# Fox value projection reworked: 512-column hi/lo matmuls into two PSUM banks, joined on the Vector engine, with the second pair of Fox score banks moved

A Trainium2 kernel in raw Bass, reviewed for correctness before it was run.

## The reference

~~~python
import jax, jax.numpy as jnp
from jax import lax
import numpy as np
D_MODEL = 2048
BATCH = 1
SEQ = 256
DEPTH = 1
CHUNK = 64
HEAD_DIM = 64
N_HEADS_SWA = 16
N_KV_SWA = 4
N_HEADS_FOX = 16
WINDOW = 128
WINDOW_CHUNKS = WINDOW // CHUNK
Q_BLOCK = 128
ROPE_THETA = 10000.0
D_FF = 5632
CONV_W = 3
EPS = 1e-5
NEG_INF = -1e30
MIX_WIDTH = (N_HEADS_SWA + N_HEADS_FOX) * HEAD_DIM
SWA_Q = N_HEADS_SWA * HEAD_DIM
SWA_KV = N_KV_SWA * HEAD_DIM
FOX_W = N_HEADS_FOX * HEAD_DIM
IN_SPLITS = (SWA_Q, SWA_KV, SWA_KV, FOX_W, FOX_W, FOX_W, N_HEADS_FOX)
IN_WIDTH = SWA_Q + 2 * SWA_KV + 3 * FOX_W + N_HEADS_FOX
kernel_name = "hymba_swa_sink_fox_convffn"
def rms_norm(x, g):
    xf = x.astype(jnp.float32)
    y = xf * lax.rsqrt(jnp.mean(xf * xf, axis=-1, keepdims=True) + EPS)
    return (y * g.astype(jnp.float32)).astype(x.dtype)
def rope(x, pos):
    half = HEAD_DIM // 2
    inv_freq = 1.0 / (ROPE_THETA ** (jnp.arange(half, dtype=jnp.float32) * (2.0 / HEAD_DIM)))
    ang = pos.astype(jnp.float32)[:, None] * inv_freq[None, :]
    cos = jnp.cos(ang)[None, :, None, :]
    sin = jnp.sin(ang)[None, :, None, :]
    xf = x.astype(jnp.float32)
    x1, x2 = xf[..., :half], xf[..., half:]
    out = jnp.concatenate([x1 * cos - x2 * sin, x2 * cos + x1 * sin], axis=-1)
    return out.astype(x.dtype)
def swa_sink_attention(q, k, v, sinks):
    B, S = q.shape[0], q.shape[1]
    NC = S // CHUNK
    G = N_HEADS_SWA // N_KV_SWA
    qc = q.reshape(B, NC, CHUNK, N_KV_SWA, G, HEAD_DIM)
    kc = k.reshape(B, NC, CHUNK, N_KV_SWA, HEAD_DIM)
    vc = v.reshape(B, NC, CHUNK, N_KV_SWA, HEAD_DIM)
    def shift_chunks(a, j):
        return jnp.pad(a, ((0, 0), (j, 0), (0, 0), (0, 0), (0, 0)))[:, :NC]
    shifts = list(range(WINDOW_CHUNKS - 1, -1, -1))
    kb = jnp.concatenate([shift_chunks(kc, j) for j in shifts], axis=2)
    vb = jnp.concatenate([shift_chunks(vc, j) for j in shifts], axis=2)
    key_shift = jnp.asarray(np.repeat(np.array(shifts), CHUNK))
    valid = jnp.arange(NC)[:, None] >= key_shift[None, :]
    scale = 1.0 / float(np.sqrt(HEAD_DIM))
    s = jnp.einsum('bnqhgd,bnkhd->bnhgqk', qc, kb).astype(jnp.float32) * scale
    s = jnp.where(valid[None, :, None, None, None, :], s, NEG_INF)
    sink = sinks.astype(jnp.float32).reshape(N_KV_SWA, G)[None, None, :, :, None, None]
    m = jnp.maximum(jnp.max(s, axis=-1, keepdims=True), sink)
    p = jnp.exp(s - m)
    denom = jnp.sum(p, axis=-1, keepdims=True) + jnp.exp(sink - m)
    w = (p / denom).astype(v.dtype)
    o = jnp.einsum('bnhgqk,bnkhd->bnqhgd', w, vb)
    return o.reshape(B, S, N_HEADS_SWA * HEAD_DIM)
def forgetting_attention(q, k, v, log_f):
    B, S = q.shape[0], q.shape[1]
    NB = S // Q_BLOCK
    F = jnp.cumsum(log_f, axis=1).transpose(0, 2, 1)
    kt = k.transpose(0, 2, 1, 3)
    vt = v.transpose(0, 2, 1, 3)
    qb = q.reshape(B, NB, Q_BLOCK, N_HEADS_FOX, HEAD_DIM).transpose(1, 0, 3, 2, 4)
    Fq = F.reshape(B, N_HEADS_FOX, NB, Q_BLOCK).transpose(2, 0, 1, 3)
    key_pos = jnp.arange(S)
    scale = 1.0 / float(np.sqrt(HEAD_DIM))
    def block(args):
        qi, Fqi, i = args
        s = jnp.einsum('bhqd,bhkd->bhqk', qi, kt).astype(jnp.float32) * scale
        s = s + Fqi[..., None] - F[:, :, None, :]
        qpos = i * Q_BLOCK + jnp.arange(Q_BLOCK)
        mask = key_pos[None, :] <= qpos[:, None]
        s = jnp.where(mask[None, None], s, NEG_INF)
        p = jax.nn.softmax(s, axis=-1).astype(vt.dtype)
        return jnp.einsum('bhqk,bhkd->bhqd', p, vt)
    out = lax.map(block, (qb, Fq, jnp.arange(NB)))
    return out.transpose(1, 0, 3, 2, 4).reshape(B, S, N_HEADS_FOX * HEAD_DIM)
def conv_gated_ffn(h, w_up, conv_w, conv_b, w_down):
    S = h.shape[1]
    u = h @ w_up
    up = jnp.pad(u, ((0, 0), (CONV_W - 1, 0), (0, 0)))
    c = conv_b + sum(up[:, j:j + S] * conv_w[j] for j in range(CONV_W))
    gate, val = c[..., :D_FF], c[..., D_FF:]
    return (jax.nn.silu(gate) * val) @ w_down
def setup_inputs(seed: int = 0) -> dict:
    key = jax.random.key(seed)
    ks = jax.random.split(key, 14)
    f32 = jnp.float32
    x = jax.random.normal(ks[0], (BATCH, SEQ, D_MODEL), f32)
    norm_mix = 1.0 + 0.02 * jax.random.normal(ks[1], (DEPTH, D_MODEL), f32)
    w_in = jax.random.normal(ks[2], (DEPTH, D_MODEL, IN_WIDTH), f32) * D_MODEL ** -0.5
    sinks = 0.5 * jax.random.normal(ks[3], (DEPTH, N_HEADS_SWA), f32)
    b_f = jax.random.uniform(ks[4], (DEPTH, N_HEADS_FOX), f32, 1.0, 5.0)
    w_o = jax.random.normal(ks[5], (DEPTH, MIX_WIDTH, D_MODEL), f32) * MIX_WIDTH ** -0.5
    norm_ffn = 1.0 + 0.02 * jax.random.normal(ks[6], (DEPTH, D_MODEL), f32)
    w_up = jax.random.normal(ks[7], (DEPTH, D_MODEL, 2 * D_FF), f32) * D_MODEL ** -0.5
    conv_w = jax.random.normal(ks[8], (DEPTH, CONV_W, 2 * D_FF), f32) * CONV_W ** -0.5
    conv_b = 0.01 * jax.random.normal(ks[9], (DEPTH, 2 * D_FF), f32)
    w_down = jax.random.normal(ks[10], (DEPTH, D_FF, D_MODEL), f32) * D_FF ** -0.5
    norm_final = 1.0 + 0.02 * jax.random.normal(ks[11], (D_MODEL,), f32)
    return {"x": x, "norm_mix": norm_mix, "w_in": w_in, "sinks": sinks, "b_f": b_f,
            "w_o": w_o, "norm_ffn": norm_ffn, "w_up": w_up, "conv_w": conv_w,
            "conv_b": conv_b, "w_down": w_down, "norm_final": norm_final}
def reference(x, norm_mix, w_in, sinks, b_f, w_o, norm_ffn, w_up, conv_w, conv_b, w_down, norm_final):
    B, S = x.shape[0], x.shape[1]
    pos = jnp.arange(S)
    split_at = [int(v) for v in np.cumsum(IN_SPLITS)[:-1]]
    for l in range(DEPTH):
        h = rms_norm(x, norm_mix[l])
        proj = h @ w_in[l]
        qa, ka, va, qf, kf, vf, f_logit = jnp.split(proj, split_at, axis=-1)
        qa = rope(qa.reshape(B, S, N_HEADS_SWA, HEAD_DIM), pos)
        ka = rope(ka.reshape(B, S, N_KV_SWA, HEAD_DIM), pos)
        va = va.reshape(B, S, N_KV_SWA, HEAD_DIM)
        out_a = swa_sink_attention(qa, ka, va, sinks[l])
        qf = qf.reshape(B, S, N_HEADS_FOX, HEAD_DIM)
        kf = kf.reshape(B, S, N_HEADS_FOX, HEAD_DIM)
        vf = vf.reshape(B, S, N_HEADS_FOX, HEAD_DIM)
        log_f = jax.nn.log_sigmoid(f_logit.astype(jnp.float32) + b_f[l].astype(jnp.float32))
        out_b = forgetting_attention(qf, kf, vf, log_f)
        mixed = jnp.concatenate([out_a, out_b], axis=-1)
        x = x + mixed @ w_o[l]
        h = rms_norm(x, norm_ffn[l])
        x = x + conv_gated_ffn(h, w_up[l], conv_w[l], conv_b[l], w_down[l])
    return rms_norm(x, norm_final)
_drawn_inputs = setup_inputs
def setup_inputs(seed=0):
    import zlib
    import numpy as np
    out = dict(_drawn_inputs(seed))
    spreads = {}
    factors = {'norm_mix': 5.78, 'sinks': 8.0, 'norm_ffn': 3.85, 'conv_b': 8.0, 'norm_final': 2.909}
    for name, (base, spread) in spreads.items():
        noise = np.random.default_rng([zlib.crc32(name.encode()), seed]).standard_normal(out[name].shape)
        drawn = base * np.exp(spread * noise) if base else spread * noise
        out[name] = __import__('jax').numpy.asarray(drawn.astype(out[name].dtype))
    for name, factor in factors.items():
        out[name] = (out[name] * factor).astype(out[name].dtype)
    return out
~~~

## The kernel before

This version passed the check below.

Parts that the change does not touch are left out, as marked.

~~~python
import numpy as np
import concourse.bass as bass
from concourse import mybir
from contextlib import ExitStack
F32 = mybir.dt.float32
R32 = mybir.dt.float32r
ALU = mybir.AluOpType
ACT = mybir.ActivationFunctionType
AX = mybir.AxisListType
P = 128
D = 2048
S = 256
KB = D // P
MT = S // P
HD = 64
NKV = 4
NH = 16
F = 5632
FB = F // P
EPS = 1e-5
QSCALE = HD ** -0.5
COL_QA, COL_KA, COL_VA = 0, 1024, 1280
COL_QF, COL_KF, COL_VF, COL_F = 1536, 2560, 3584, 4608
RING = 4
WARM = 8
WARM_AGAIN = 6
LEAD = 3
TILE = 1024
VA_COLS = 256 + NH
SLOT = 4 * VA_COLS
QUADS = 4
UP_STEPS = FB // 2
QUAD_STEPS = 8
UP_DVE_STEPS = 8
GROUPS = D // 512
DOWN_TILES = FB // 2
T_KA = 4
T_QUAD = 8
QUAD_TILES = 16
T_WO = T_QUAD + QUADS * QUAD_TILES
PAIRS = KB // 2
T_UP = T_WO + GROUPS * PAIRS
UP_TILES = 8
T_DOWN = T_UP + UP_STEPS * UP_TILES
OUT_CUTS = (0, 512, 1024, 1536, D)
UP_SPLITS = [[], [4], [5], [6], [], [8], [9], [10]]
LAST = RING
T_END = T_DOWN + GROUPS * DOWN_TILES
WO_ORDER = [(0, 0), (0, 1), (0, 2), (0, 4), (0, 5), (0, 6), (1, 0), (1, 1), (0, 3), (0, 7),
            (1, 2), (1, 4), (1, 5), (1, 6), (1, 3), (1, 7)] + [(n, p) for n in (2, 3) for p in range(PAIRS)]
WO_LAST = [max(s for s, (g, _) in enumerate(WO_ORDER) if g == n) for n in range(GROUPS)]
WO_FIRST = [min(s for s, (g, _) in enumerate(WO_ORDER) if g == n) for n in range(GROUPS)]
NEXT = QUAD_TILES
PE_SCORES = 13
SOFTMAX = 14
DVE_NORM_A = 15
ACT_EXP = {15: 0, NEXT: 1}
DVE_NORM = {NEXT: 0, NEXT + 1: 1}
TURN_A = NEXT + 1
TURN = {NEXT + 2: 0, NEXT + 3: 1}
PE_VALUES = NEXT + 4
EVACUATE = NEXT + 5
BIAS_SLOTS = [6, 9, 10, 11]
X_TURN_AFTER = 1
class Steps:
    def __init__(self, eng, sem):
        self.eng, self.sem, self.base, self.k, self.i, self.per = eng, sem, 0, 0, 0, 0
    def loop(self, i, first, per):
        self.base, self.k = self.base + self.k - first * per, 0
        self.i, self.per = i, per
    def end(self, passes_end):
        assert self.k == self.per, f"steps per pass: {self.k}"
        self.base, self.k, self.i, self.per = self.base + passes_end * self.per, 0, 0, 0
    def done(self, ins):
        ins.then_inc(self.sem, 1)
        self.k += 1
    def wait(self):
        self.eng.wait_ge(self.sem, self.i * self.per + (self.base + self.k))
class Sbuf:
    def __init__(self, nc):
# ... lines 81 to 84 left out
        return t
def program(nc, x, norm_mix, w_in, sinks, b_f, w_o, norm_ffn, w_up, conv_w, conv_b, w_down, norm_final,
            ident_c, tri_c, mask_b_c, cos_c, sin_c, out):
    ctx = ExitStack()
    with ctx:
        sbuf = Sbuf(nc)
        sb = sbuf.place
        def ps(name, shape):
            return ctx.enter_context(nc.psum_tensor(name, shape, F32))
        def sem(name):
            return ctx.enter_context(nc.semaphore(name))
        raw = sb("raw", [P, RING, SLOT])
        hi = sb("hi", [P, RING, SLOT], R32)
        lo = sb("lo", [P, RING, SLOT], R32)
        nat = sb("nat", [P, MT, D])
        act_at = sbuf.cursor
        act_split = sb("act_split", [P, 2, KB, S], R32)
        act_hi, act_lo = act_split[:, 0], act_split[:, 1]
        ident = sb("ident", [P, P])
        ones = sb("ones", [P, P])
        cst = sb("cst", [P, 384])
        r2b = sb("r2b", [P, S])
        small = sb("small", [P, 96])
        region = sbuf.cursor
        g_hi = sb("g_hi", [P, FB, S], R32)
        g_lo = sb("g_lo", [P, FB, S], R32)
# ... lines 111 to 159 left out
        assert sbuf.cursor <= nc.sbuf_usable_end
        sbuf.cursor = act_at
        gfin = sb("gfin", [P, D])
        sq_out = sb("sq_out", [P, MT, 512])
        z_gain = sb("z_gain", [P, MT, 512])
        pj = ps("pj", [P, 4, 512])
        sc_ps = ps("sc_ps", [P, 2, 512])
        tr_ps = ps("tr_ps", [P, 2, 512])
        x_six = [pj[:, 2], sc_ps[:, 0], sc_ps[:, 1], tr_ps[:, 1], tr_ps[:, 0], pj[:, 3]]
        x_banks = [x_six[c % 6] for c in range(KB)]
        wo_banks = [(sc_ps[:, 0], sc_ps[:, 1]), (pj[:, 1], pj[:, 2])]
        yt_banks = (pj[:, 3], pj[:, 0])
        fox_banks = [(tr_ps[:, 0], tr_ps[:, 1]), (pj[:, 3], pj[:, 0])]
        up_banks = [[tr_ps[:, 0], tr_ps[:, 1]], [pj[:, 0], pj[:, 1]]]
        d_w = [sem(f"d_w{i}") for i in range(RING)]
        d_x = [sem(f"d_x{i}") for i in range(4)]
        d_bias = [sem(f"d_bias{i}") for i in range(4)]
        d_id, d_nrm, d_cnv, d_cst, d_tab, d_gf, d_out = (sem(n) for n in (
            "d_id", "d_nrm", "d_cnv", "d_cst", "d_tab", "d_gf", "d_out"))
        hi_done, lo_done, mm_done = sem("hi_done"), sem("lo_done"), sem("mm_done")
        hi_part, lo_part = sem("hi_part"), sem("lo_part")
        act_step, dve_step, pool_step = sem("act_step"), sem("dve_step"), sem("pool_step")
        cst_t, cst_c = sem("cst_t"), sem("cst_c")
        x_t, xhi, xlo = sem("x_t"), sem("xhi"), sem("xlo")
        half_s, kq_s, evac_d, evac_a = sem("half_s"), sem("kq_s"), sem("evac_d"), sem("evac_a")
        ones_s = sem("ones_s")
        rms1_root, rms1_done, diag_done, rms1_ps, r1b_done = (sem(n) for n in (
            "rms1_root", "rms1_done", "diag_done", "rms1_ps", "r1b_done"))
        f_abs, f_ln, nlf_s, fcum_ps, fcum_s, nft_ps, nft_s, nft_out, bias_s = (sem(n) for n in (
            "f_abs", "f_ln", "nlf_s", "fcum_ps", "fcum_s", "nft_ps", "nft_s", "nft_out",
            "bias_s"))
        tri_s, kta_s, swap_s, krope_s, nsink_s, quad_s, fq_s = (sem(n) for n in (
            "tri_s", "kta_s", "swap_s", "krope_s", "nsink_s", "quad_s", "fq_s"))
        va_s, never_s, sa_s, sf_s, maxa_s, expa_s, read_s, negmax_s, exp_s, proba_s, prob_s = (sem(n) for n in (
            "va_s", "never_s", "sa_s", "sf_s", "maxa_s", "expa_s", "read_s", "negmax_s", "exp_s", "proba_s", "prob_s"))
        pt_ps, pt_s, pv_s, mixhi_s, mixlo_s = (sem(n) for n in ("pt_ps", "pt_s", "pv_s", "mixhi_s", "mixlo_s"))
        y_s, yt_ps, yhi_s, ylo_s, ysq_s, y2_tot, y2_root, r2_s, diag2_s, r2_ps, r2b_s = (sem(n) for n in (
# ... lines 197 to 201 left out
        nft_dram = nc.dram_tensor("nft_dram", (NH, S), F32).ap()
# ... lines 203 to 205 left out
        wdn = w_down[0].rearrange("(t c p) n -> t p c n", p=P, c=2)
        def narrow(t, slot):
            return t[:, slot, 0:TILE].rearrange("p (c n) -> p c n", c=4)
        def wide(t, slot):
            return t[:, slot, 0:TILE].rearrange("p (c n) -> p c n", c=2)
        def with_gates(t, slot):
            return t[:, slot].rearrange("p (c n) -> p c n", c=4)
        flat = prob[:]
# ... lines 214 to 238 left out
        def _(sp):
# ... lines 240 to 243 left out
            for c in range(4):
                load_x(c)
                sp.dma_start(with_gates(raw, c)[:, :, 0:256], win[c][:, :, COL_VA:COL_VA + 256]).then_inc(d_w[c], 16)
                sp.dma_start(with_gates(raw, c)[:, :, 256:VA_COLS], win[c][:, :, COL_F:COL_F + NH]).then_inc(d_w[c], 16)
            def load(t, slot, dst, src):
                sp.wait_ge(lo_done, t - (RING - 1))
                sp.dma_start(dst, src).then_inc(d_w[slot], 16)
            def load_unit(t, w, col, kts=range(4)):
                for k, kt in enumerate(kts):
                    load(t + k, k, narrow(raw, k), w[kt][:, :, bass.ds(col, 256)])
            load_unit(T_KA, win, COL_KA, range(2))
            for dst, src in ((cos_t[:], cos_c), (sin_t[:], sin_c), (tri_f[:], tri_c), (mask_b[:], mask_b_c)):
                sp.dma_start(dst, src).then_inc(d_tab, 16)
            for k in range(2, 4):
                load(T_KA + k, k, narrow(raw, k), win[k][:, :, COL_KA:COL_KA + 256])
# ... lines 259 to 283 left out
        def _(pool):
            pool.memset(ones[:], 1.0).then_inc(ones_s, 1)
            for j in range(3):
                pool.dma_start(rows[0:2 * FB, 1 + j], conv_w[0, j].rearrange("(b p) -> b p", p=P)).then_inc(d_cnv, 16)
            pool.dma_start(rows[0:2 * FB, 4], conv_b.rearrange("a (b p) -> (a b) p", p=P)).then_inc(d_cnv, 16)
            for dst, src in ((nsink[:, 0], sinks[0].partition_broadcast(P)), (nsink[:, 1], sinks[0].partition_broadcast(P)), (bf_b[:], b_f[0].partition_broadcast(P))):
                pool.dma_start(dst, src).then_inc(d_cst, 16)
            for c in range(4):
                pool.wait_ge(d_x[c], 32)
            pool.wait_ge(evac_a, 1)
            pool.wait_ge(va_s, 2)
            pool.wait_ge(nlf_s, 2)
# ... lines 296 to 318 left out
        def _(act):
            act.dma_start(ident[:], ident_c).then_inc(d_id, 16)
            act.dma_start(rows[0:KB, 0], norm_mix.rearrange("a (b p) -> (a b) p", p=P)).then_inc(d_nrm, 16)
            act.dma_start(rows[KB:2 * KB, 0], norm_ffn.rearrange("a (b p) -> (a b) p", p=P)).then_inc(d_nrm, 16)
            st = Steps(act, act_step)
            def split_hi(t, slot):
                act.wait_ge(d_w[slot], (t - slot) * (16 // RING) + 32)
                act.wait_ge(mm_done, t - (RING - 1))
                act.activation(hi[:, slot, 0:TILE], raw[:, slot, 0:TILE], ACT.Copy).then_inc(hi_done, 1)
            def split_hi_part(t, c):
                act.wait_ge(d_w[t], 32)
                ins = act.activation(with_gates(hi, t)[:, c], with_gates(raw, t)[:, c], ACT.Copy)
                ins.then_inc(hi_done if c == 3 else hi_part, 1)
            act.wait_ge(cst_t, 1)
            act.activation(cst[:, 0:2 * KB], pj[:, 3, 0:2 * KB], ACT.Copy).then_inc(cst_c, 1)
            act.wait_ge(cst_c, 1)
            for c in range(KB):
                act.wait_ge(x_t, c // 2 + 1)
                act.activation(act_hi[:, c], x_banks[c][:, 0:S], ACT.Copy,
                               scale=g1[:, c:c + 1]).then_inc(xhi, 1)
                if c % 2 == 1:
                    split_hi_part(c // 4, c % 4 - 1)
                    split_hi_part(c // 4, c % 4)
            def rope_swap(scale):
                part = rope_a[:].rearrange("p a n -> p (a n)")
                for o in range(0, P, 32):
                    i = o ^ 32
                    ins = act.activation(swap[o:o + 32].rearrange("p a n -> p (a n)"), part[i:i + 32], ACT.Copy, scale=scale)
                ins.then_inc(swap_s, 1)
            def cross_half(pair, dst):
                act.activation(dst[:], pj[:, 2 * pair:2 * pair + 2, S:2 * S], ACT.Copy).then_inc(half_s, 1)
            def values(bank, dst):
                act.activation(dst[:, 0], bank[:, 0:S], ACT.Copy, scale=r1c[:, 0:1])
                act.activation(dst[:, 1], bank[:, S:2 * S], ACT.Copy, scale=r1c[:, 1:2]).then_inc(evac_a, 1)
            for c in range(4):
                act.wait_ge(d_x[c], 32)
            for m in range(MT):
                split_hi(4 + m, m)
                if m > 0:
                    st.wait()
                st.done(act.activation(flat[:, 0:D], nat[:, m, :], ACT.Square, accum_out=ss1[:, m:m + 1]))
            split_hi(6, 2)
            act.wait_ge(pad_s, 1)
            st.wait()
            act.activation(root1, ss1, ACT.Sqrt, bias=eps, scale=1.0 / D).then_inc(rms1_root, 1)
            for s in range(4):
                split_hi(T_KA + s + LEAD, (s + LEAD) % RING)
                if s == 0:
                    act.wait_ge(rms1_done, 1)
                    act.wait_ge(mm_done, 4)
                    for m in range(MT):
                        ins = act.activation(va[:, 2 * m], pj[:, m, 0:256], ACT.Copy, scale=r1c[:, m:m + 1])
                    ins.then_inc(evac_a, 1)
                if s == 1:
                    act.wait_ge(evac_a, 1)
                    act.activation(va[0:64, 1], va[64:128, 0], ACT.Copy).then_inc(va_s, 1)
                    act.activation(va[64:128, 1], va[0:64, 2], ACT.Copy).then_inc(va_s, 1)
                if s == 2:
                    act.wait_ge(f_abs, 1)
# ... lines 378 to 380 left out
                    act.wait_ge(rms1_ps, 1)
                    act.activation(r1b[:], sc_ps[:, 0, 0:S], ACT.Copy).then_inc(r1b_done, 1)
                if s == 3:
                    act.wait_ge(mm_done, T_KA + 4)
                    cross_half(1, rope_a)
            def attention(s, q):
# ... lines 387 to 401 left out
                if s == TURN_A:
                    act.wait_ge(pt_ps, q * 3 + 1)
                    act.activation(prob_t[:, 0:1024].rearrange("p (h n) -> p h n", h=2), tr_ps[:], ACT.Copy).then_inc(pt_s, 1)
                if s in TURN:
                    p = TURN[s]
                    act.wait_ge(pt_ps, q * 3 + (p + 2))
                    act.activation(turned_f[:, p], tr_ps[:, :, 0:384], ACT.Copy).then_inc(pt_s, 1)
                if s == EVACUATE:
                    for n, chunk in enumerate((0, 8)):
                        act.wait_ge(pv_s, q * 2 + (n + 1))
                        act.activation(mix_hi[:, bass.ds(q * 2 + chunk, 2), :].rearrange("p a n -> p (a n)"), tr_ps[:, n],
                                       ACT.Copy).then_inc(mixhi_s, 1)
            def quad(j, attend):
                for s in range(QUAD_TILES):
# ... lines 416 to 436 left out
                    elif s == 2:
                        act.wait_ge(krope_s, 1)
                        for h in range(2):
                            for e in range(2):
                                act.activation(kta[h * 64:h * 64 + 64, e::2, :], qa[e * 64:e * 64 + 64],
                                               ACT.Copy).then_inc(kta_s, 1)
                    elif s == 1:
                        act.wait_ge(fcum_ps, 1)
                        act.activation(fcum[:].rearrange("p a n -> p (a n)"), tr_ps[:, 0, 0:MT * NH], ACT.Copy,
                                       scale=-1.0).then_inc(fcum_s, 1)
                        act.wait_ge(nft_ps, 1)
                        act.activation(nft[:], sc_ps[0:NH, 1, 0:S], ACT.Copy).then_inc(nft_s, 1)
                        act.wait_ge(cst_t, 2)
                        act.activation(cst[:, 2 * KB:384], tr_ps[:, 1, 128:480], ACT.Copy).then_inc(cst_c, 1)
                    elif s == 3:
                        act.activation(small[:, 24:25], eps, ACT.Exp)
                    attention(s, j)
                    if s == 15:
                        act.wait_ge(mm_done, j * QUAD_TILES + (T_QUAD + 16))
                        values(pj[:, 2], vf)
            quad(0, False)
            with act.Fori(1, QUADS) as j:
                quad(j, True)
            def y_squares(n):
                if n > 0:
                    act.wait_ge(ysq_s, MT * n)
                for m in range(MT):
                    act.wait_ge(y_s, 2 * n + m + 1)
                    act.activation(ysq[:, m], nat[:, m, n * 512:(n + 1) * 512], ACT.Square,
                                   accum_out=ss2[:, m, n:n + 1]).then_inc(ysq_s, 1)
            def y_hi(n):
                for b in range(4):
# ... lines 469 to 471 left out
                    act.activation(act_hi[:, k], yt_banks[b // 2][:, (b % 2) * S:(b % 2 + 1) * S], ACT.Copy,
                                   scale=g2[:, k:k + 1]).then_inc(yhi_s, 1)
            for s, (n, pair) in enumerate(WO_ORDER):
                split_hi(T_WO + s + LEAD, (s + LEAD) % RING)
# ... lines 476 to 478 left out
                if s - 1 in WO_LAST:
                    y_hi(WO_LAST.index(s - 1))
            def up_step(i, first):
                for s in range(UP_TILES):
                    for t in [LEAD] if first and s == 0 else UP_SPLITS[s]:
# ... lines 484 to 486 left out
                    if first and s == 1:
                        act.wait_ge(y2_tot, 1)
                        act.activation(root2, tot2, ACT.Sqrt, bias=eps, scale=1.0 / D).then_inc(y2_root, 1)
                    if first and s == 3:
                        act.wait_ge(r2_ps, 1)
                        act.activation(r2b[:], pj[:, 2, 0:S], ACT.Copy).then_inc(r2b_s, 1)
                    if s in (3, 7):
                        v = s // 4
                        act.wait_ge(mm_done, i * UP_TILES + (T_UP + s + 1))
                        for b in range(2):
                            act.activation(up_r[:, b], up_banks[v][b][:, S:2 * S], ACT.Copy).then_inc(upr_s, 1)
                        split_hi(i * UP_TILES + (T_UP + s + RING), s % RING)
                        for b in range(2):
                            act.wait_ge(u_s, i * 4 + (2 * v + b + 1))
                            act.activation(conv_o[:, v, b], ub[:, v, b, 2:S + 2], ACT.Identity,
                                           scale=tap(2, i * 2 + (b + v * FB)), bias=tap(3, i * 2 + (b + v * FB))).then_inc(c0_s, 1)
                    if s == 5:
                        act.wait_ge(conv_s, i * 4 + 2)
# ... lines 505 to 507 left out
                    if s == 7:
                        for b in range(2):
                            act.wait_ge(gated_s, i * 2 + (b + 1))
                            act.activation(g_hi[:, bass.ds(i * 2 + b, 1), :].rearrange("p a n -> p (a n)"), silu[:, b],
                                           ACT.Copy).then_inc(ghi_s, 1)
            up_step(0, True)
            with act.Fori(1, UP_STEPS) as i:
# ... lines 515 to 543 left out
        def _(dve):
# ... lines 545 to 580 left out
            def join_halves(pair, dst, n):
                dve.wait_ge(half_s, n)
                dve.tensor_tensor(dst[:], dst[:], pj[:, 2 * pair:2 * pair + 2, 0:S], ALU.add).then_inc(evac_d, 1)
                dve.wait_ge(evac_d, n)
            def rope(dst, scale):
                st.done(dve.scalar_tensor_tensor(rope_a[:], rope_a[:], scale,
                                                 cos_r[:].unsqueeze(1).broadcast_to([P, 2, S]), ALU.mult, ALU.mult))
# ... lines 588 to 590 left out
            for s in range(4):
                split_lo(T_KA + s + LEAD, (s + LEAD) % RING)
                if s == 1:
                    dve.wait_ge(evac_a, 1)
                    for m in range(MT):
                        st.done(dve.scalar_tensor_tensor(fg[:, 0, m], pj[:, m, 256:VA_COLS], r1c[:, m:m + 1],
                                                         bf_b[:], ALU.mult, ALU.add))
                    st.wait()
                    dve.scalar_tensor_tensor(fg[:, 1], fg[:, 0], -1.0, fg[:, 0], ALU.mult, ALU.max).then_inc(f_abs, 1)
                    st.done(dve.tensor_scalar(fg[:, 4], fg[:, 0], 0.0, None, ALU.min))
                if s == 2:
# ... lines 602 to 614 left out
            def attention(s, q):
# ... lines 616 to 624 left out
                for p in range(2) if s == SOFTMAX else ():
# ... lines 626 to 629 left out
                    for t, (c0, c1) in enumerate(((0, 128), (128, 384))):
                        for h in range(2):
                            i = 2 * p + h
                            ins = dve.scalar_tensor_tensor(prob_f[:, p, h, c0:c1], fox_banks[p][h][:, c0:c1],
                                                           fq[:, t, i:i + 1], bias[:, i, c0:c1], ALU.add, ALU.add)
                    ins.then_inc(read_s, 1)
                    dve.wait_ge(read_s, q * 2 + (p + 1))
                    for t, (c0, c1) in enumerate(((0, 128), (128, 384))):
                        ins = dve.tensor_reduce(stat_f[:, p, 0, 2 * t:2 * t + 2], prob_f[:, p, :, c0:c1], AX.X, ALU.max,
                                                negate=True)
                    ins.then_inc(negmax_s, 1)
                if s == DVE_NORM_A:
# ... lines 642 to 646 left out
                    dve.tensor_tensor(prob_a, prob_a, stat_a[:, 4].unsqueeze(2).broadcast_to([P, 8, P]),
                                      ALU.mult).then_inc(proba_s, 1)
                if s in DVE_NORM:
                    p = DVE_NORM[s]
                    dve.wait_ge(exp_s, q * 2 + (p + 1))
                    st.done(dve.reciprocal(stat_f[:, p, 2], stat_f[:, p, 1]))
                    st.wait()
                    for t, (c0, c1) in enumerate(((0, 128), (128, 384))):
                        pr = prob_f[:, p, :, c0:c1]
                        ins = dve.tensor_tensor(pr, pr, stat_f[:, p, 2, 2 * t:2 * t + 2].unsqueeze(2).broadcast_to([P, 2, c1 - c0]),
                                                ALU.mult)
                    ins.then_inc(prob_s, 1)
                if s == EVACUATE:
                    for n, chunk in enumerate((0, 8)):
                        dve.wait_ge(mixhi_s, q * 2 + (n + 1))
                        mh = mix_hi[:, bass.ds(q * 2 + chunk, 2), :].rearrange("p a n -> p (a n)").bitcast(F32)
                        dve.tensor_tensor(mix_lo[:, bass.ds(q * 2 + chunk, 2), :].rearrange("p a n -> p (a n)"), tr_ps[:, n], mh,
                                          ALU.subtract).then_inc(mixlo_s, 1)
            def quad(j, attend):
                for s in range(QUAD_TILES):
                    if s in (8, 12):
                        pair, dst, scale = (1, kf, 1.0) if s == 8 else (0, qf, QSCALE)
                        join_halves(pair, dst, j * 3 + (3 if s == 8 else 4))
                        dve.scalar_tensor_tensor(dst[:], dst[:], scale, r1b[:].unsqueeze(1).broadcast_to([P, 2, S]), ALU.mult,
                                                 ALU.mult).then_inc(kq_s, 1)
                    split_lo(j * QUAD_TILES + (T_QUAD + s + LEAD), (s + LEAD) % RING)
                    if s == 4:
# ... lines 674 to 688 left out
                    elif s in BIAS_SLOTS:
# ... lines 690 to 693 left out
                        dve.tensor_tensor(kb[:, :, 0:P], kb[:, :, P:2 * P], mask, ALU.add)
                        dve.tensor_tensor(kb[:, :, 2 * P:384], kb[:, :, 2 * P:384], mask, ALU.add).then_inc(bias_s, 1)
                    attention(s, j)
            quad(0, False)
# ... lines 698 to 701 left out
            def make_y(n):
                for m in range(MT):
                    cols = nat[:, m, n * 512:(n + 1) * 512]
                    dve.tensor_tensor(cols, wo_banks[n % 2][m], cols, ALU.add).then_inc(y_s, 1)
            def y_lo(n):
                for b in range(4):
# ... lines 708 to 713 left out
            for s, (n, pair) in enumerate(WO_ORDER):
# ... lines 715 to 719 left out
                if s - 1 in WO_LAST:
                    y_lo(WO_LAST.index(s - 1))
            def up_step(i, first):
                if not first:
                    st.loop(i, 1, UP_DVE_STEPS)
                for s in range(UP_TILES):
                    for t in [LEAD] if first and s == 0 else UP_SPLITS[s]:
                        split_lo(i * UP_TILES + (T_UP + t), t % RING)
                    if first and s == 0:
                        y_lo(GROUPS - 1)
                        dve.wait_ge(ysq_s, MT * GROUPS)
                        dve.tensor_reduce(tot2, ss2, AX.X, ALU.add).then_inc(y2_tot, 1)
                    if first and s == 1:
                        st.done(dve.memset(ub[:, :, :, 0:2], 0.0))
# ... lines 734 to 777 left out
            def make_z(n, tiles):
                bank = sc_ps if n % 2 == 0 else tr_ps
                for m in tiles:
                    dve.tensor_tensor(nat[:, m, n * 512:(n + 1) * 512], bank[:, m],
                                      nat[:, m, n * 512:(n + 1) * 512], ALU.add).then_inc(z_s, 1)
            def gain(n):
                dve.wait_ge(zsq_s, n + 1)
# ... lines 785 to 788 left out
            for t in range(GROUPS * DOWN_TILES):
# ... lines 790 to 799 left out
                if kt == 5 and n == 3:
                    dve.tensor_reduce(small[:, 26:28], ss3[:, :, 0:3], AX.X, ALU.add).then_inc(z_tot, 1)
                    dve.wait_ge(z_tot, 1)
                    dve.tensor_scalar(part3, small[:, 26:28], 1.0 / D, EPS, ALU.mult, ALU.add).then_inc(part_s, 1)
            for m in range(MT):
                dve.wait_ge(last_s, m + 1)
# ... lines 806 to 812 left out
                for c0, c1 in zip(OUT_CUTS[1:3], OUT_CUTS[2:4]):
                    dve.tensor_scalar(nat[:, m, c0:c1], nat[:, m, c0:c1], r3[:, m:m + 1], None, ALU.mult).then_inc(fin_d, 1)
                dve.wait_ge(zsq_s, 4 + m)
                dve.tensor_scalar(nat[:, m, 3 * 512:D], z_gain[:, m], r3[:, m:m + 1], None, ALU.mult).then_inc(fin_d, 1)
        @block.tensor
        def _(pe):
# ... lines 819 to 834 left out
            for pr in range(2):
                turn_x_pair(pr)
                if pr == 0:
                    pe.wait_ge(d_nrm, 32)
                    pe.transpose(pj[:, 3, 0:2 * KB], rows[0:2 * KB, 0, :], ident[0:2 * KB, 0:2 * KB]).then_inc(cst_t, 1)
            warm(WARM_AGAIN)
            def mm3(dst, a_hi, a_lo, b_hi, b_lo, start=False):
                pe.matmul(dst, a_hi, b_hi, start=start, stop=False, skip_group_check=True)
                pe.matmul(dst, a_hi, b_lo, start=False, stop=False, skip_group_check=True)
                return pe.matmul(dst, a_lo, b_hi, start=False, stop=True, skip_group_check=True)
            def features(t, slot, pair, kt, first):
                pe.wait_ge(lo_done, t + 1)
                wh, wl = narrow(hi, slot), narrow(lo, slot)
                for c in range(4):
                    k = 4 * kt + c
                    for b in range(2):
                        bank = pj[:, 2 * pair + b]
                        pe.matmul(bank.rearrange("p (a n) -> p a n", a=2), wh[:, c, b * P:(b + 1) * P], act_split[:, :, k, :],
                                  start=first and c == 0, stop=False, skip_group_check=True)
                        ins = pe.matmul(bank[:, 0:S], wl[:, c, b * P:(b + 1) * P], act_hi[:, k], start=False, stop=True,
                                        skip_group_check=True)
                ins.then_inc(mm_done, 1)
            def tokens(t, slot, bank, kt, first, scores_ready):
                pe.wait_ge(lo_done, t + 1)
                wh, wl = narrow(hi, slot), narrow(lo, slot)
                for c in range(4):
                    for m in range(MT):
                        k = 4 * kt + c
                        if c == 3 and m == 1 and kt == PE_SCORES % 4:
                            scores_ready()
                        ins = mm3(bank[:, m * S:(m + 1) * S], act_hi[:, k, m * P:(m + 1) * P],
                                  act_lo[:, k, m * P:(m + 1) * P], wh[:, c], wl[:, c],
                                  start=first and c == 0 and m == 0)
                ins.then_inc(mm_done, 1)
            for kt in range(4):
                wh, wl = with_gates(hi, kt), with_gates(lo, kt)
                for c in range(4):
                    k = 4 * kt + c
                    pe.wait_ge(xlo, k + 1)
                    if c == 3:
                        pe.wait_ge(lo_done, kt + 1)
                    else:
                        pe.wait_ge(lo_part, 3 * kt + c + 1)
                    for m in range(MT):
                        ins = mm3(pj[:, m, 0:VA_COLS], act_hi[:, k, m * P:(m + 1) * P],
# ... lines 880 to 884 left out
            for kt in range(4):
                features(T_KA + kt, kt, 1, kt, kt == 0)
                if kt == 2:
# ... lines 888 to 891 left out
                    ins.then_inc(rms1_ps, 1)
            def scores_ready(j, attend):
                pe.wait_ge(quad_s, j + 1)
                pe.wait_ge(krope_s, j + 2)
# ... lines 896 to 923 left out
                                            stop=True, skip_group_check=True)
                ins.then_inc(sf_s, 1)
            def values_a(q):
                pe.wait_ge(pt_s, q * 3 + 3)
                for v, c0, c1, moving in ((0, 0, 2, lambda h: turned_a[:, h, :, :, 0:64]),
                                          (1, 2, 3, lambda h: turned_a[:, h, 1:2, :, 64:128]),
                                          (2, 3, 4, lambda h: turned_a[:, h, 0:1, :, 64:128])):
                    for h in range(2):
                        dst = tr_ps[h * HD:(h + 1) * HD, 0].rearrange("k (e c n) -> k c e n", e=2, c=4)[:, c0:c1]
                        ins = pe.matmul(dst, vq[:, v], moving(h), start=v == 0, stop=True, skip_group_check=True)
                ins.then_inc(pv_s, 1)
            def values_fox(q):
                pe.wait_ge(evac_a, q + 2)
                for p in range(2):
                    for k in range(2):
                        for h in range(2):
                            i = p * 2 + h
                            ins = pe.matmul(tr_ps[h * HD:(h + 1) * HD, 1, p * S + k * P:(p + 1) * S], vf[:, k, i * HD:(i + 1) * HD],
                                            turned_f[:, p, h, k * S:S + k * P], start=p == 0 and k == 0, stop=k == 1,
                                            skip_group_check=True)
                ins.then_inc(pv_s, 1)
            def attention(s, q):
                if s == TURN_A:
                    pe.wait_ge(proba_s, q + 1)
                    for i in range(8):
# ... lines 949 to 961 left out
            def quad(j, attend):
                for s in range(QUAD_TILES):
                    n, kt = divmod(s, 4)
                    if kt == 0:
                        if n == 0:
                            if attend:
                                pe.wait_ge(evac_d, j * 3 + 1)
                                pe.wait_ge(read_s, j * 2)
                            else:
                                pe.wait_ge(evac_a, 1)
                                pe.wait_ge(f_abs, 1)
                        if n == 1:
                            if attend:
                                pe.wait_ge(evac_a, j + 1)
                            else:
                                pe.wait_ge(evac_d, 1)
                        if n == 2:
                            pe.wait_ge(evac_d, j * 3 + 2)
                        if n == 3:
                            pe.wait_ge(evac_d, j * 3 + 3)
                    t = j * QUAD_TILES + (T_QUAD + s)
                    if n < 3:
                        features(t, kt, n % 2, kt, kt == 0)
                    else:
                        tokens(t, kt, pj[:, 2], kt, kt == 0, lambda: scores_ready(j, attend))
                    if attend:
                        attention(s + NEXT, j - 1)
                    elif s == 1:
                        pe.wait_ge(nlf_s, 2)
                        pe.wait_ge(tri_s, 1)
                        for m in range(MT):
                            for k in range(m + 1):
                                t0 = 0 if k == m else P
                                for n, part in enumerate((nlf_hi, nlf_lo)):
                                    ins = pe.matmul(tr_ps[:, 0, m * NH:(m + 1) * NH], tri[:, t0:t0 + P], part[:, k],
                                                    start=m == 0 and k == 0 and n == 0, stop=True, skip_group_check=True)
                        ins.then_inc(fcum_ps, 1)
# ... lines 999 to 1017 left out
                    for m in range(MT):
                        pe.wait_ge(y_s, 2 * n + m + 1)
                        o = (b % 2) * S + m * P
                        k = 4 * n + b
                        ins = pe.transpose(yt_banks[b // 2][:, o:o + P], nat[:, m, k * P:(k + 1) * P], ident[:])
                    if b % 2 == 1:
                        ins.then_inc(yt_ps, 1)
            for s, (n, pair) in enumerate(WO_ORDER):
                if s == WO_FIRST[0]:
                    pe.wait_ge(expa_s, QUADS)
                if s == WO_FIRST[1]:
                    pe.wait_ge(evac_d, 3 * QUADS + 1)
                    pe.wait_ge(evac_a, QUADS + 1)
                if s in WO_FIRST[2:]:
                    pe.wait_ge(y_s, 2 * n - 2)
                if (n, pair) == (0, QUADS - 1):
                    pe.wait_ge(mixlo_s, 2 * QUADS - 1)
                if (n, pair) == (0, 2 * QUADS - 1):
                    pe.wait_ge(mixlo_s, 2 * QUADS)
                pe.wait_ge(lo_done, T_WO + s + 1)
                wh, wl = wide(hi, s % RING), wide(lo, s % RING)
                for c in range(2):
                    k = 2 * pair + c
                    for m in range(MT):
                        ins = mm3(wo_banks[n % 2][m], mix_hi[:, k, m * P:(m + 1) * P], mix_lo[:, k, m * P:(m + 1) * P],
# ... lines 1043 to 1045 left out
                if s - 1 in WO_LAST:
                    if s - 1 == WO_LAST[0]:
                        pe.wait_ge(mixlo_s, 2 * QUADS)
                    turn_y(WO_LAST.index(s - 1))
            def up_step(i, first):
                for s in range(UP_TILES):
                    v, kt = divmod(s, 4)
# ... lines 1053 to 1121 left out
NAMES = ("x", "norm_mix", "w_in", "sinks", "b_f", "w_o", "norm_ffn", "w_up", "conv_w", "conv_b", "w_down", "norm_final")
def kernel(**inputs):
# ... lines 1124 to 1128 left out
    args = [nc.dram_tensor(name, a.shape, mybir.dt.from_np(a.dtype), kind="ExternalInput").ap()
            for name, a in arrays.items()]
    result = nc.dram_tensor("result", (1, S, D), F32, kind="ExternalOutput").ap()
# ... lines 1132 to 1134 left out
~~~

## The change

The Fox value projection used three 256-column matmuls per token block and contraction block, all accumulating in one PSUM bank. The change places `hi` and `lo` in one `split` tensor, so a single 512-column matmul forms hi·hi and hi·lo side by side, and a second matmul adds lo·hi. Each token block gets its own bank, `pj[:, 2]` or `pj[:, 3]`. The Scalar engine evacuates the cross half, and the Vector engine adds the scaled main half at slot `JOIN_VALUES`. The second pair of Fox score banks moves to `pj[:, 0]` and `pj[:, 1]` to free `pj[:, 3]`.

~~~diff
--- before.py
+++ after.py
@@ -59,8 +59,9 @@
 TURN_A = NEXT + 1
 TURN = {NEXT + 2: 0, NEXT + 3: 1}
 PE_VALUES = NEXT + 4
 EVACUATE = NEXT + 5
+JOIN_VALUES = NEXT + 2
 BIAS_SLOTS = [6, 9, 10, 11]
 X_TURN_AFTER = 1
 class Steps:
     def __init__(self, eng, sem):
@@ -93,10 +94,10 @@
             return ctx.enter_context(nc.psum_tensor(name, shape, F32))
         def sem(name):
             return ctx.enter_context(nc.semaphore(name))
         raw = sb("raw", [P, RING, SLOT])
-        hi = sb("hi", [P, RING, SLOT], R32)
-        lo = sb("lo", [P, RING, SLOT], R32)
+        split = sb("split", [P, 2, RING, SLOT], R32)
+        hi, lo = split[:, 0], split[:, 1]
         nat = sb("nat", [P, MT, D])
         act_at = sbuf.cursor
         act_split = sb("act_split", [P, 2, KB, S], R32)
         act_hi, act_lo = act_split[:, 0], act_split[:, 1]
@@ -168,9 +169,9 @@
         x_six = [pj[:, 2], sc_ps[:, 0], sc_ps[:, 1], tr_ps[:, 1], tr_ps[:, 0], pj[:, 3]]
         x_banks = [x_six[c % 6] for c in range(KB)]
         wo_banks = [(sc_ps[:, 0], sc_ps[:, 1]), (pj[:, 1], pj[:, 2])]
         yt_banks = (pj[:, 3], pj[:, 0])
-        fox_banks = [(tr_ps[:, 0], tr_ps[:, 1]), (pj[:, 3], pj[:, 0])]
+        fox_banks = [(tr_ps[:, 0], tr_ps[:, 1]), (pj[:, 0], pj[:, 1])]
         up_banks = [[tr_ps[:, 0], tr_ps[:, 1]], [pj[:, 0], pj[:, 1]]]
         d_w = [sem(f"d_w{i}") for i in range(RING)]
         d_x = [sem(f"d_x{i}") for i in range(4)]
         d_bias = [sem(f"d_bias{i}") for i in range(4)]
@@ -180,8 +181,9 @@
         hi_part, lo_part = sem("hi_part"), sem("lo_part")
         act_step, dve_step, pool_step = sem("act_step"), sem("dve_step"), sem("pool_step")
         cst_t, cst_c = sem("cst_t"), sem("cst_c")
         x_t, xhi, xlo = sem("x_t"), sem("xhi"), sem("xlo")
+        vf_s = sem("vf_s")
         half_s, kq_s, evac_d, evac_a = sem("half_s"), sem("kq_s"), sem("evac_d"), sem("evac_a")
         ones_s = sem("ones_s")
         rms1_root, rms1_done, diag_done, rms1_ps, r1b_done = (sem(n) for n in (
             "rms1_root", "rms1_done", "diag_done", "rms1_ps", "r1b_done"))
@@ -346,11 +348,11 @@
                     ins = act.activation(swap[o:o + 32].rearrange("p a n -> p (a n)"), part[i:i + 32], ACT.Copy, scale=scale)
                 ins.then_inc(swap_s, 1)
             def cross_half(pair, dst):
                 act.activation(dst[:], pj[:, 2 * pair:2 * pair + 2, S:2 * S], ACT.Copy).then_inc(half_s, 1)
-            def values(bank, dst):
-                act.activation(dst[:, 0], bank[:, 0:S], ACT.Copy, scale=r1c[:, 0:1])
-                act.activation(dst[:, 1], bank[:, S:2 * S], ACT.Copy, scale=r1c[:, 1:2]).then_inc(evac_a, 1)
+            def values():
+                act.activation(vf[:, 0], pj[:, 2, S:2 * S], ACT.Copy, scale=r1c[:, 0:1])
+                act.activation(vf[:, 1], pj[:, 3, S:2 * S], ACT.Copy, scale=r1c[:, 1:2]).then_inc(evac_a, 1)
             for c in range(4):
                 act.wait_ge(d_x[c], 32)
             for m in range(MT):
                 split_hi(4 + m, m)
@@ -452,9 +454,9 @@
                         act.activation(small[:, 24:25], eps, ACT.Exp)
                     attention(s, j)
                     if s == 15:
                         act.wait_ge(mm_done, j * QUAD_TILES + (T_QUAD + 16))
-                        values(pj[:, 2], vf)
+                        values()
             quad(0, False)
             with act.Fori(1, QUADS) as j:
                 quad(j, True)
             def y_squares(n):
@@ -655,8 +657,13 @@
                         pr = prob_f[:, p, :, c0:c1]
                         ins = dve.tensor_tensor(pr, pr, stat_f[:, p, 2, 2 * t:2 * t + 2].unsqueeze(2).broadcast_to([P, 2, c1 - c0]),
                                                 ALU.mult)
                     ins.then_inc(prob_s, 1)
+                if s == JOIN_VALUES:
+                    dve.wait_ge(evac_a, q + 2)
+                    for m in range(MT):
+                        ins = dve.scalar_tensor_tensor(vf[:, m], pj[:, 2 + m, 0:S], r1c[:, m:m + 1], vf[:, m], ALU.mult, ALU.add)
+                    ins.then_inc(vf_s, 1)
                 if s == EVACUATE:
                     for n, chunk in enumerate((0, 8)):
                         dve.wait_ge(mixhi_s, q * 2 + (n + 1))
                         mh = mix_hi[:, bass.ds(q * 2 + chunk, 2), :].rearrange("p a n -> p (a n)").bitcast(F32)
@@ -853,19 +860,20 @@
                                   start=first and c == 0, stop=False, skip_group_check=True)
                         ins = pe.matmul(bank[:, 0:S], wl[:, c, b * P:(b + 1) * P], act_hi[:, k], start=False, stop=True,
                                         skip_group_check=True)
                 ins.then_inc(mm_done, 1)
-            def tokens(t, slot, bank, kt, first, scores_ready):
+            def tokens(t, slot, kt, first, scores_ready):
                 pe.wait_ge(lo_done, t + 1)
-                wh, wl = narrow(hi, slot), narrow(lo, slot)
+                both = split[:, :, slot, 0:TILE].rearrange("p a (c n) -> p a c n", c=4)
                 for c in range(4):
                     for m in range(MT):
-                        k = 4 * kt + c
+                        k, bank, rows = 4 * kt + c, pj[:, 2 + m], slice(m * P, (m + 1) * P)
                         if c == 3 and m == 1 and kt == PE_SCORES % 4:
                             scores_ready()
-                        ins = mm3(bank[:, m * S:(m + 1) * S], act_hi[:, k, m * P:(m + 1) * P],
-                                  act_lo[:, k, m * P:(m + 1) * P], wh[:, c], wl[:, c],
-                                  start=first and c == 0 and m == 0)
+                        pe.matmul(bank.rearrange("p (a n) -> p a n", a=2), act_hi[:, k, rows], both[:, :, c],
+                                  start=first and c == 0, stop=False, skip_group_check=True)
+                        ins = pe.matmul(bank[:, 0:S], act_lo[:, k, rows], both[:, 0, c], start=False, stop=True,
+                                        skip_group_check=True)
                 ins.then_inc(mm_done, 1)
             for kt in range(4):
                 wh, wl = with_gates(hi, kt), with_gates(lo, kt)
                 for c in range(4):
@@ -932,9 +940,9 @@
                         dst = tr_ps[h * HD:(h + 1) * HD, 0].rearrange("k (e c n) -> k c e n", e=2, c=4)[:, c0:c1]
                         ins = pe.matmul(dst, vq[:, v], moving(h), start=v == 0, stop=True, skip_group_check=True)
                 ins.then_inc(pv_s, 1)
             def values_fox(q):
-                pe.wait_ge(evac_a, q + 2)
+                pe.wait_ge(vf_s, q + 1)
                 for p in range(2):
                     for k in range(2):
                         for h in range(2):
                             i = p * 2 + h
@@ -971,9 +979,9 @@
                                 pe.wait_ge(evac_a, 1)
                                 pe.wait_ge(f_abs, 1)
                         if n == 1:
                             if attend:
-                                pe.wait_ge(evac_a, j + 1)
+                                pe.wait_ge(vf_s, j)
                             else:
                                 pe.wait_ge(evac_d, 1)
                         if n == 2:
                             pe.wait_ge(evac_d, j * 3 + 2)
@@ -982,9 +990,9 @@
                     t = j * QUAD_TILES + (T_QUAD + s)
                     if n < 3:
                         features(t, kt, n % 2, kt, kt == 0)
                     else:
-                        tokens(t, kt, pj[:, 2], kt, kt == 0, lambda: scores_ready(j, attend))
+                        tokens(t, kt, kt, kt == 0, lambda: scores_ready(j, attend))
                     if attend:
                         attention(s + NEXT, j - 1)
                     elif s == 1:
                         pe.wait_ge(nlf_s, 2)
@@ -1026,9 +1034,10 @@
                 if s == WO_FIRST[0]:
                     pe.wait_ge(expa_s, QUADS)
                 if s == WO_FIRST[1]:
                     pe.wait_ge(evac_d, 3 * QUADS + 1)
-                    pe.wait_ge(evac_a, QUADS + 1)
+                    pe.wait_ge(vf_s, QUADS)
+                    pe.wait_ge(read_s, 2 * QUADS)
                 if s in WO_FIRST[2:]:
                     pe.wait_ge(y_s, 2 * n - 2)
                 if (n, pair) == (0, QUADS - 1):
                     pe.wait_ge(mixlo_s, 2 * QUADS - 1)
~~~

## The check

The check is the build for the chip, then a run in the instruction-level simulator with its race detector on. The run must end, and the outputs must be finite and agree with the reference within bounds. The ways it can end:

A. it passes
B. a data race: two accesses to the same memory (SBUF, PSUM or DRAM) that nothing orders, a PSUM bank conflict among them
C. a semaphore race: a wait that different increments can meet, or an increment or clear that is not ordered with a wait and can change what the wait sees
D. deadlock or hang: instructions wait on each other for ever, whether the build finds the cycle, the simulator stops, or the run times out
E. NaN or inf turns up in an output or on the way
F. wrong values: finite, but they differ from the reference by more than the check allows
G. a read of memory that was never written or still holds another tile's data, or an access out of bounds
H. the build refuses the kernel: no space, an operand or instruction that the hardware rules do not allow, or a check of the builder such as low-precision accumulation
I. the chip stops the program with an error

## The review, before the run

**Banks pj2 and pj3.** In quad j, `features` for kf fills both at n=1, and `tokens` refills both at n=3.
- The refill waits `evac_d, j * 3 + 3`. The count is 1 for ka, then 3 per quad (qa, kf, qf), so this is the kf join. That join reads both banks and itself waited for the Scalar engine's cross-half read through `half_s`.
- `values()` reads columns S:2S of both banks after `mm_done` reaches the end of slot 15.
- The Vector join waits `evac_a, q + 2`. `evac_a` is 1 from va plus one per quad, so quad q gives q+2. The two engines never read one bank together.
- The next write is n=1 of quad j, after `pe.wait_ge(vf_s, j)`. This covers the joins of quads 0 to j-1 and, through the Vector engine's own wait, the Scalar reads.

**Banks pj0 and pj1 for Fox scores.** The scores need qf, whose join (`evac_d` j*3+4) reads exactly these banks, so both are free when qf is ready. The Vector engine reads them at SOFTMAX while the PE writes only pj2 and pj3. Quad j+1 overwrites them at n=0 after `read_s` reaches (j + 1) * 2, with two increments per quad.

**Output projection.** Group 1 uses pj1 and pj2 from s=6. It waits `evac_d` 13, `vf_s` 4 and `read_s` 8, and all three are final totals. `turn_y(0)` uses pj3 and pj0 at s=10, behind those waits in PE order.

**Deadlock.** The PE needs `vf_s` j at slot 4 of quad j, and the Vector engine gives it at slot 2.
- The Vector side needs `evac_a` from the previous quad's slot 15, exponentials from slots 0 and 1, and `hi_done` for the tile of slot 5. That split needs only PE slots up to 1.
- Nothing waits on PE slot 4. In the tail the join is at WO slot 2, ahead of PE slots 4 and 6.

**vf reuse.** The Scalar engine writes vf at slot 15 after `mm_done`. The PE passes `values_fox(j-1)` at slot 4 of that quad, which waited `vf_s, q + 1`. The old readers and the old join are therefore ordered before the new write.

**Accumulation flags.** `start=first and c == 0` now fires for each m, which is right because each m owns a bank. The PSUM page of the Trainium skill says such a start clears the whole 2 KiB bank. The first matmul covers all 512 columns, and the second only adds to 0:S. This is the pattern `features` already uses.

**Shapes.** `both[:, :, c]` is [P, 2, 256] with outer step RING*SLOT = 4352. It matches `bank.rearrange("p (a n) -> p a n", a=2)` and stays at 512 fp32 columns. `hi` and `lo` become views, as `act_hi` and `act_lo` already are. The local `rows` shadows the tensor only inside `tokens`. All call arguments line up.

**Numerics.** The sum is r1c·(hi·lo) + r1c·(hi·hi + lo·hi), the same three products as before. The scale is per token partition, as it should be. Only the rounding order changes.

**Operands.** The join has one PSUM input, one SBUF input, a [P,1] scalar and an in-place SBUF output with the same access pattern. That is legal and close to the existing `fg` instruction.

**Semaphores.** Only the Vector engine increments `vf_s`, four times in all, and only the PE waits on it. One more semaphore is harmless.

**Least trusted.** The `fox_banks` move deserves the least trust, because the score matmuls and their waits are in elided lines. An elided user of pj1 or pj3 in slots 12 to 15 would collide. The visible waits leave no such user, and qf readiness necessarily follows the release of pj0 and pj1. Second is the dtype of `vf`: the join reads it without a bitcast, but `join_halves` treats its `dst` in the same way.

A 0.87, B 0.05, C 0.01, D 0.02, E 0.005, F 0.02, G 0.005, H 0.02, I 0.00

Forecast: A.

## The result

The version passed the check. It also gave the right result on a Trainium2 chip.

## Which parts matter

Each of these was run through the same check:

- the change without its part at lines 936 to 975 (from `pe.wait_ge(evac_a, q + 2)`) of the kernel before: failed with a data race ("PsumBankConflict: PSUM bank conflict (core 0): PE WRITE(pj) and the earlier DVE READ(pj) both use PSUM bank 2, partitions 0-31, and nothing orders them: the earlier instruction is DVE instruction #120 and engine PE is only synchronized with DVE instructions through #118. Two engines may not access one 2048-byte PSUM bank within the same 32-partition quadrant at the same time, reads included and whether or not their bytes overlap (here partitions 0-127 on DVE and 0-127 on PE): the bank is one single-ported RAM per partition and the hardware does not arbit")

## Why

**Banks pj2 and pj3: decided by a run.** The new Vector instruction at `JOIN_VALUES` reads `pj[:, 2 + m, 0:S]` after the Scalar engine has read the cross half. It becomes the last reader of both banks before `features` refills them at n=1.

The old wait, `pe.wait_ge(evac_a, j + 1)`, counts only the Scalar reads. The change replaces it with `pe.wait_ge(vf_s, j)`. `vf_s` rises once per quad, on the m=1 join, so count j covers quads 0 to j-1.

With the PE waits at n=1 and in `values_fox` both left as they were, the check reported "PE WRITE(pj) and the earlier DVE READ(pj) both use PSUM bank 2". The tool adds that the PE was synchronised with Vector instructions only "through #118", while the read was #120.

The kf join can be ruled out as that reader, because `evac_d, j * 3 + 3` already orders it before n=3. That leaves the value join. Taking bank 2 as `pj[:, 2]` is an inference from `pj` being placed first.

**The two waits, which were removed together.** In a quad that attends, the PE meets `vf_s, j` at slot 4 in code order. It then calls `attention(s + NEXT, j - 1)`, whose `values_fox(j - 1)` waits for the same count. The first wait therefore decides inside the loop. The wait in `values_fox` matters for the last quad, whose attention runs after the loop. Neither was removed alone (not run).

**Scalar to Vector.** `dve.wait_ge(evac_a, q + 2)` counts one increment from va and one per quad, so quad 0 needs 2. A slip to q + 1 would be met without that quad's values. The join might still be ordered, because the Vector engine waits on `exp_s` one slot earlier for the second exponential, which `ACT_EXP` places at `NEXT`, after `values()` at slot 15; the `evac_a` wait states the dependence directly (not run).

**vf reuse.** The Scalar engine overwrites `vf` at slot 15 only after `mm_done`. By then the PE has passed the join's semaphore and issued `values_fox` at slot 4.

**The Fox score banks.** Token block 1 now accumulates in `pj[:, 3]`, which the second score pair used to occupy. That pair moves to `pj[:, 0]` and `pj[:, 1]`, which the qf join has just released. The next write there is n=0 of the following quad, behind `pe.wait_ge(read_s, j * 2)` with two increments per quad. Keeping the old banks would put scores and values in one bank (not run).

**Numerics.** The first matmul gives hi·hi and hi·lo in 512 columns, and the second adds lo·hi to the left half. Each token block owns its bank, so `start=first and c == 0` clears no other group's bits. This fits the zero-region rule on the PSUM page of the Trainium skill. The join applies `r1c` to the left half, and the Scalar engine has already applied it to the right.

**Not settled.** The new output-projection waits, `vf_s, QUADS` and `read_s, 2 * QUADS`, were not removed in any run. Other semaphores may already cover them. Several Fox score waits stand in lines left out.

## On a chip

This version also gave the right result on a Trainium2 chip, so little is left open for this shape beyond other timings, which no run shown covers. The PSUM page of the Trainium skill says colliding accesses to one bank and quadrant are not arbitrated on hardware: they raise an error and can return wrong data, so the `vf_s` ordering matters on the chip as well.

## The review in hindsight

The forecast was right. The step that decided it was the bank-by-bank account of pj2 and pj3, which includes "The next write is n=1 of quad j, after `pe.wait_ge(vf_s, j)`." The run with the old `evac_a` waits kept at n=1 and in `values_fox` failed with a PE write against an earlier Vector read, in a bank that account covers.

Two statements in the deadlock part were loose. "exponentials from slots 0 and 1" does not match `ACT_EXP = {15: 0, NEXT: 1}`: the exponentials come at slot 15 and slot 0, and slots 0 and 1 are the Vector normalisations.

"Nothing waits on PE slot 4" is too broad, since later splits wait on `mm_done` past that slot. The argument needs only that nothing ahead of the join does, and the review's count for the slot-2 split supports that.

The review gave least trust to the move of `fox_banks`. No run tested that move alone, so the ranking is neither confirmed nor refuted.

## What to carry to other kernels

When evacuation of a PSUM bank moves from one engine to two in sequence, find every wait that meant "the bank is free" and point it at the last reader; here the waits on the first reader's semaphore gave a bank conflict. Check separately the consumer of the result and the next writer of the bank, since both used the old semaphore. When an accumulator spreads into another bank, list that bank's other users and the wait ahead of each one's next write.
